# A change to a kernel

A Trainium2 kernel in Tile. Each change is traced through the code before it is run; then its result is given, and at the end why.

## The inputs

From the reference program:

~~~python
D_MODEL = 1024
BATCH = 1
SEQ = 1024
DEPTH = 1
PLE_DIM = 256
MLA_HEADS = 8
QK_NOPE = 64
QK_ROPE = 32
V_HEAD = 64
Q_LORA = 384
KV_LORA = 256
ROPE_THETA = 10000.0
Q_BLOCK = 128
SSM_WIDTH = 512
SSM_GROUP = 16
SSM_GROUPS = SSM_WIDTH // SSM_GROUP
SSM_STATE = 64
DT_MIN = 1e-3
DT_MAX = 1e-1
D_FF = 2816
LN_EPS = 1e-5
RMS_EPS = 1e-6
ALPHA = (2.0 * DEPTH) ** 0.25
BETA = (8.0 * DEPTH) ** -0.25
MLA_WIDTH = MLA_HEADS * V_HEAD
SPLIT_POINTS = (Q_LORA,
                Q_LORA + KV_LORA,
                Q_LORA + KV_LORA + QK_ROPE,
                Q_LORA + KV_LORA + QK_ROPE + SSM_WIDTH,
                Q_LORA + KV_LORA + QK_ROPE + SSM_WIDTH + D_MODEL)
IN_COLS = Q_LORA + KV_LORA + QK_ROPE + SSM_WIDTH + 2 * D_MODEL
kernel_name = "hybrid_mla_s5_macaron_deepnorm_encoder"
_first_inputs = setup_inputs
_narrow_inputs = setup_inputs
~~~

The reference program's inputs, by name, type and shape:

~~~text
x: float32 [1, 1024, 1024]
p: float32 [1, 1, 1024, 256]
ffn1_w1: float32 [1, 1024, 2816]
ffn1_w3: float32 [1, 1024, 2816]
ffn1_w2: float32 [1, 2816, 1024]
ln1_g: float32 [1, 1024]
ln1_b: float32 [1, 1024]
w_in: float32 [1, 1024, 3232]
q_norm_g: float32 [1, 384]
kv_norm_g: float32 [1, 256]
w_uq: float32 [1, 384, 8, 96]
w_uk: float32 [1, 256, 8, 64]
w_uv: float32 [1, 256, 8, 64]
w_o_attn: float32 [1, 512, 1024]
ssm_lam_re_f: float32 [1, 32, 64]
ssm_lam_im_f: float32 [1, 32, 64]
ssm_log_dt_f: float32 [1, 32]
ssm_b_re_f: float32 [1, 32, 64, 16]
ssm_b_im_f: float32 [1, 32, 64, 16]
ssm_c_re_f: float32 [1, 32, 16, 64]
ssm_c_im_f: float32 [1, 32, 16, 64]
ssm_lam_re_b: float32 [1, 32, 64]
ssm_lam_im_b: float32 [1, 32, 64]
ssm_log_dt_b: float32 [1, 32]
ssm_b_re_b: float32 [1, 32, 64, 16]
ssm_b_im_b: float32 [1, 32, 64, 16]
ssm_c_re_b: float32 [1, 32, 16, 64]
ssm_c_im_b: float32 [1, 32, 16, 64]
ssm_d: float32 [1, 32, 16]
w_glu: float32 [1, 512, 512]
w_o_ssm: float32 [1, 512, 1024]
w_out: float32 [1, 1024, 1024]
ln2_g: float32 [1, 1024]
ln2_b: float32 [1, 1024]
ffn2_w1: float32 [1, 1024, 2816]
ffn2_w3: float32 [1, 1024, 2816]
ffn2_w2: float32 [1, 2816, 1024]
ln3_g: float32 [1, 1024]
ln3_b: float32 [1, 1024]
ple_w_proj: float32 [1, 256, 1024]
ple_w_gate: float32 [1, 1024, 1024]
ln4_g: float32 [1, 1024]
ln4_b: float32 [1, 1024]
~~~

## The kernel

This version passes the check below. Parts that the changes do not touch are left out, as marked.

~~~python
from contextlib import ExitStack
from itertools import chain
import concourse.bass as bass
from concourse import mybir
from concourse.masks import make_identity
from concourse._compat import with_exitstack
F32 = mybir.dt.float32
F32R = mybir.dt.float32r
BF16 = mybir.dt.bfloat16
I32 = mybir.dt.int32
AF = mybir.ActivationFunctionType
ALU = mybir.AluOpType
AX = mybir.AxisListType
PSUM = bass.MemoryType.PSUM
DRAM = bass.MemoryType.DRAM
ALPHA = 2.0 ** 0.25
LN_EPS = 1e-5
RMS_EPS = 1e-6
D = 1024
NF = 22
HEADS = 8
SCALE = 96.0 ** -0.5
CH = 3
HB = 3
RAW = 4
NP = NF // 2
DUOS = [(p, min(2, NP - p)) for p in range(0, NP, 2)]
@with_exitstack
def layer_kernel(ctx, tc, A):
    nc = tc.nc
    enter = ctx.enter_context
    V, S, G, PE = nc.vector, nc.scalar, nc.gpsimd, nc.tensor
    cst = enter(tc.tile_pool(name="cst", bufs=1))
    wts = enter(tc.tile_pool(name="wts", bufs=3))
    xts = enter(tc.tile_pool(name="xts", bufs=4))
    sml = enter(tc.tile_pool(name="sml", bufs=4))
    dram = enter(tc.tile_pool(name="dram", bufs=1, space=DRAM))
    pup = enter(tc.tile_pool(name="pup", bufs=2, space=PSUM))
    pdn = enter(tc.tile_pool(name="pdn", bufs=4, space=PSUM))
    idt = cst.tile([128, 128], F32, name="idt")
    make_identity(nc, idt)
    def split(src, hi, lo):
        a = S.activation(hi, src, AF.Copy)
        return a, V.tensor_tensor(out=lo, in0=src, in1=hi.bitcast(F32), op=ALU.subtract)
    def load_raw(src, n=1024, note=None):
        raw = wts.tile([128, n], F32, tag="raw", bufs=RAW, name="raw")
        dma = nc.sync.dma_start(raw, src)
        if note is not None:
            note.append(dma)
        return raw
    def wload(src, tag="u", pool=None, bufs=None, n=1024):
        pool = pool or wts
        raw = load_raw(src, n)
        hi = pool.tile([128, n], F32R, tag=tag if tag == "v" else tag + "h", bufs=bufs, name="whi")
        lo = pool.tile([128, n], F32R, tag=tag if tag == "v" else tag + "l", bufs=bufs, name="wlo")
        split(raw, hi, lo)
        return hi, lo
    def mm3(out, pairs):
        n, last = 0, 3 * len(pairs) - 1
        for (ah, al), (bh, bl) in pairs:
            for a, b in ((ah, bh), (ah, bl), (al, bh)):
                PE.matmul(out, lhsT=a, rhs=b, start=(n == 0), stop=(n == last))
                n += 1
    def xtiles():
        hi = [xts.tile([128, 8, 512], F32R, tag="x", name="xhi") for _ in range(2)]
        lo = [xts.tile([128, 8, 512], F32R, tag="x", name="xlo") for _ in range(2)]
        return hi, lo
    def up(ps, w, xT, h):
        wh, wl = w
        mm3(ps, [((wh[:, k * 128:k * 128 + 128], wl[:, k * 128:k * 128 + 128]),
                  (xT[0][h][:, k, :], xT[1][h][:, k, :])) for k in range(8)])
    def up_pair(ps, ws, xT, h):
        for k in range(8):
            ks = slice(k * 128, k * 128 + 128)
            for p, (wh, wl) in zip(ps, ws):
                for i, (a, b) in enumerate(((wh, xT[0]), (wh, xT[1]), (wl, xT[0]))):
                    PE.matmul(p, lhsT=a[:, ks], rhs=b[h][:, k, :],
                              start=(k == 0 and i == 0), stop=(k == 7 and i == 2))
    def ln_params(t, g, b):
        for i, src in enumerate((g, b)):
            nc.sync.dma_start(t[:, i, :], src.to_broadcast([128, D]))
        return t[:, 0, :], t[:, 1, :]
    def layer_norm(a, sums, gt, bt, pool, out=None):
        nm, sq, v, y, rs = [sml.tile([128, 1], F32, tag=f"ln{i}", name=f"ln{i}") for i in range(5)]
        V.tensor_scalar(out=nm, in0=sums[:, 0:1], scalar1=sums[:, 1:2], scalar2=-1.0 / D,
                        op0=ALU.add, op1=ALU.mult)
        scratch = pool.tile([128, 1024], BF16, tag="s", bufs=2, name="scr")
        S.activation(scratch, a, AF.Square, bias=nm, accum_out=sq)
        V.tensor_scalar(out=v, in0=sq, scalar1=1.0 / D, scalar2=LN_EPS, op0=ALU.mult, op1=ALU.add)
        S.activation(sq, v, AF.Sqrt)
        V.reciprocal(y, sq)
        V.tensor_tensor(out=sq, in0=y, in1=y, op=ALU.mult)
        V.tensor_tensor(out=sq, in0=sq, in1=v, op=ALU.mult)
        V.tensor_scalar(out=sq, in0=sq, scalar1=-0.5, scalar2=1.5, op0=ALU.mult, op1=ALU.add)
        V.tensor_tensor(out=rs, in0=y, in1=sq, op=ALU.mult)
        cs = [slice(0, 1024)] if out is None else [slice(c, c + 512) for c in (0, 512)]
        for c in cs:
            V.scalar_tensor_tensor(out=a[:, c], in0=a[:, c], scalar=nm, in1=gt[:, c], op0=ALU.add, op1=ALU.mult)
        for c in cs:
            V.scalar_tensor_tensor(out=a[:, c], in0=a[:, c], scalar=rs, in1=bt[:, c], op0=ALU.mult, op1=ALU.add)
            if out is not None:
                nc.sync.dma_start(out[:, c], a[:, c])
    def transpose_in(a, j, xT, late):
        hi, lo = xT
        h, c = divmod(j, 4)
        cs = slice(c * 128, c * 128 + 128)
        n = 4 if late else 8
        for k0 in range(0, 8, n):
            t = (pdn if late else pup).tile([128, n * 128], F32, tag="dn" if late else "up", name="tln")
            for k in range(n):
                PE.transpose(t[:, k * 128:k * 128 + 128], a[:, (k0 + k) * 128:(k0 + k) * 128 + 128], idt)
            split(t.rearrange("p (k n) -> p k n", k=n), hi[h][:, k0:k0 + n, cs], lo[h][:, k0:k0 + n, cs])
    def blocks_of(xa, tb, tc_, td):
        a, b = slice(0, 4), slice(4, 8)
        return {1: [t[:, a, :] for t in xa], 2: [t[:, b, :] for t in xa],
                6: [t[:, a, :] for t in tb], 5: [t[:, b, :] for t in tb],
                7: [t[:, a, :] for t in tc_], 3: [t[:, b, :] for t in tc_],
                4: [td[:, a, :], td[:, b, :]]}
    def turned(srcs):
        t = pup.tile([128, 512 * len(srcs)], F32, tag="up", name="tln")
        for i, src in enumerate(srcs):
            for k in range(4):
                PE.transpose(t[:, i * 512 + k * 128:i * 512 + k * 128 + 128], src[:, k * 128:k * 128 + 128], idt)
        return t.rearrange("p (k n) -> p k n", n=128)
    def transpose_blocks(a, j, X):
        (xa, _, tc_, td), c = X, j % 4
        cs = slice(c * 128, c * 128 + 128)
        t = turned((a[j][:, 0:512], a[j][:, 512:1024]))
        if j < 4:
            split(t, xa[0][:, :, cs], xa[1][:, :, cs])
            return
        split(t[:, 0:4, :], td[:, 0:4, cs], td[:, 4:8, cs])
        split(t[:, 4:8, :], tc_[0][:, 4:8, cs], tc_[1][:, 4:8, cs])
    def differences(b11, b21, b12, b22):
        V.tensor_tensor(out=b22, in0=b22, in1=b12, op=ALU.subtract)
        V.tensor_tensor(out=b12, in0=b12, in1=b11, op=ALU.subtract)
        V.tensor_tensor(out=b11, in0=b22, in1=b11, op=ALU.add)
        V.tensor_tensor(out=b21, in0=b21, in1=b11, op=ALU.subtract)
    behind_splits = []
    def norm_in(steps, acc, gt, bt, xT, pool, done=None, lag=3, blocks=False):
        ready = []
        def bring(late):
            j = ready.pop(0)
            if blocks:
                transpose_blocks(acc, j, xT)
            else:
                transpose_in(acc[j], j, xT, late)
            if done:
                done(j)
        def finish(n=8):
            while ready and n:
                bring(True)
                n -= 1
        for j, sums in steps:
            with ExitStack() as after:
                for i in behind_splits:
                    after.enter_context(tc.issue_after(i.ins))
                layer_norm(acc[j], sums, gt, bt, pool)
            ready.append(j)
            if len(ready) > lag and ready[0] < 4:
                bring(False)
        return finish
    def down(acc, hs, ws, first, last):
        for j in range(8):
            sums = sml.tile([128, 2], F32, tag="sums", bufs=8, name="sums")
            for n in range(2):
                js, ns = slice(j * 128, j * 128 + 128), slice(n * 512, n * 512 + 512)
                p = pdn.tile([128, 512], F32, tag="dn", name="pd")
                mm3(p, [((h[0][:, js], h[1][:, js]), (w[0][:, ns], w[1][:, ns]))
                        for h, w in zip(hs, ws)])
                a = acc[j][:, ns]
                if first or last:
                    V.scalar_tensor_tensor(out=a, in0=a, scalar=ALPHA if first else 1.0, in1=p,
                                           op0=ALU.mult, op1=ALU.add,
                                           accum_out=sums[:, n:n + 1] if last else None)
                else:
                    V.tensor_tensor(out=a, in0=a, in1=p, op=ALU.add)
            yield j, sums
    def prod(out, a, b, first):
        n = 0
        for k in range(4):
            ks = slice(k * 128, k * 128 + 128)
            for x, y in ((a[0], b[0]), (a[0], b[1]), (a[1], b[0])):
                PE.matmul(out, lhsT=x[:, ks], rhs=y[:, k, :], start=(first and n == 0), stop=(n == 11),
                          skip_group_check=True)
                n += 1
    def slabs_in(src, p):
        return load_raw(src[p]), load_raw(src[p + NP])
    def sums_of(fp, r1, r2, hl=None):
        l, r = slice(0, 512), slice(512, 1024)
        if hl is None:
            hl = [wts.tile([128, 1024], F32R, tag=t, name=n) for t, n in (("uh", "whi"), ("ul", "wlo"))]
            split(r1, *hl)
        c = fp.tile([128, 1024], F32, tag="v", bufs=4, name="c")
        V.tensor_tensor(out=c[:, r], in0=r2[:, l], in1=r2[:, r], op=ALU.add)
        V.tensor_tensor(out=c[:, l], in0=c[:, r], in1=r1[:, l], op=ALU.subtract)
        sh, sl = [wts.tile([128, 1024], F32R, tag=t, name=n) for t, n in (("uh", "shi"), ("ul", "slo"))]
        split(c, sh, sl)
        V.tensor_tensor(out=r2[:, l], in0=r1[:, l], in1=r2[:, l], op=ALU.subtract)
        th, tl = [fp.tile([128, 1024], F32R, tag="v", bufs=4, name=n) for n in ("thi", "tlo")]
        split(r2, th, tl)
        V.tensor_tensor(out=r1[:, l], in0=r1[:, r], in1=c[:, l], op=ALU.subtract)
        f = fp.tile([128, 1024], F32R, tag="v", bufs=4, name="fhl")
# ... lines 204 to 207 left out
    def plain(B, ws, half, row, s):
        u, g = [pdn.tile([128, 512], F32, tag="dn", name=n) for n in ("pu", "pg")]
        for i, b in enumerate(((B[1], B[2]), (B[4], B[3]))[half]):
            for k in range(4):
                ks = slice(i * 512 + k * 128, i * 512 + k * 128 + 128)
                for o, w in zip((u, g), ws):
                    wh, wl = w[row]
                    for m, (x, y) in enumerate(((wh, 0), (wh, 1), (wl, 0))):
                        PE.matmul(o, lhsT=x[:, ks], rhs=b[y][:, k, :], start=(i == 0 and k == 0 and m == 0),
                                  stop=(i == 1 and k == 3 and m == 2), skip_group_check=True)
            yield
        S.activation(s, u, AF.Silu)
        V.scalar_tensor_tensor(out=s, in0=s, scalar=0.5, in1=g, op0=ALU.mult, op1=ALU.mult)
    def ffn_up(fp, X, w1, w3, hd, first):
        l, r = slice(0, 512), slice(512, 1024)
        def big(name):
            return fp.tile([128, 1024], F32, tag="a", bufs=8, name=name)
        def product(A, B, left, right, d21, begun):
            x, z = begun
            y = pup.tile([128, 512], F32, tag="up", name="py")
            S.activation(left[:, l], x, AF.Copy)
            prod(x, A[6], B[6], False)
            V.tensor_tensor(out=left[:, l], in0=left[:, l], in1=z, op=ALU.add)
            S.activation(left[:, r], x, AF.Copy)
            prod(y, A[5], B[5], True)
            S.activation(right[:, r], y, AF.Copy)
            prod(x, A[7], B[7], False)
            V.tensor_tensor(out=right[:, r], in0=right[:, r], in1=x, op=ALU.add)
            prod(y, A[3], B[3], False)
            V.tensor_tensor(out=left[:, r], in0=left[:, r], in1=y, op=ALU.add)
            prod(x, A[4], B[4], False)
            d21(x)
        def banks():
            return [pdn.tile([128, 512], F32, tag="dn", name=n) for n in ("px", "pz")]
        def start(A, B):
            x, z = banks()
            prod(x, A[1], B[1], True)
            prod(z, A[2], B[2], True)
            return x, z
        def finish(p, s1, s2):
            c1, c2 = big("c1"), big("c2")
            V.tensor_tensor(out=c1[:, l], in0=s1[:, r], in1=s2[:, r], op=ALU.add)
            V.tensor_tensor(out=c1[:, r], in0=c1[:, l], in1=s1[:, l], op=ALU.subtract)
            V.tensor_tensor(out=c2[:, l], in0=s1[:, l], in1=s1[:, r], op=ALU.subtract)
            V.tensor_tensor(out=c2[:, r], in0=s2[:, l], in1=c1[:, r], op=ALU.subtract)
            for i, t in ((1, s1[:, l]), (2, s2[:, l]), (4, s2[:, r]), (5, c1[:, l]), (6, c1[:, r]),
                         (7, c2[:, l]), (3, c2[:, r])):
                nc.sync.dma_start(hd[i - 1][p // 2][:, p % 2, :], t)
        s0, ends = first()
        for p in range(1, NP):
            A1 = sums_of(fp, *slabs_in(w1, p))
            begun = start(A1, X)
            if p == 1:
                ends()
                finish(0, *s0)
            s1, s2 = big("s1"), big("s2")
            product(A1, X, s1, s2, lambda x: S.activation(s2[:, l], x, AF.Silu), begun)
# ... lines 265 to 268 left out
            def times(x):
                V.scalar_tensor_tensor(out=s2[:, l], in0=s2[:, l], scalar=0.5, in1=x, op0=ALU.mult, op1=ALU.mult)
            product(A3, X, e1, e2, times, start(A3, X))
            V.scalar_tensor_tensor(out=s1, in0=s1, scalar=0.5, in1=e1, op0=ALU.mult, op1=ALU.mult)
            V.scalar_tensor_tensor(out=s2[:, r], in0=s2[:, r], scalar=0.5, in1=e2[:, r],
                                   op0=ALU.mult, op1=ALU.mult)
            finish(p, s1, s2)
    def ffn_down(fp, acc, x0, hd, w2, homes, hs):
        W, ends = {}, {}
        sums = [sml.tile([128, 2], F32, tag="sums", bufs=8, name="sums") for _ in range(8)]
        def block(i, q):
            p, n = DUOS[q]
            t, o = (W[i], p) if p < 8 else (ends[i[0]], 3 * i[1] + p - 8)
            return t[:, o:o + n, :]
        def fetch(i):
            if i[0] not in ends:
                ends[i[0]] = homes["end", i[0]]("w2e", F32)
            W[i] = homes[i]("w2w", F32)
            for q in range(len(DUOS)):
                p, n = DUOS[q]
                behind(lambda: nc.sync.dma_start(block(i, q), w2[i[0], i[1]][:, p:p + n, :]))
        def behind(load):
            if hs:
                with tc.issue_after(hs[-1].ins):
                    load()
            else:
                load()
        X = [pdn.tile([128, 512], F32, tag="dn", name="pd") for _ in range(4)]
        follows = {1: 5, 5: 6, 6: 3, 3: 7, 7: 2, 2: 4}
        ahead = None
        def hload(i, q):
            n = DUOS[q][1] * 512
            return load_raw(hd[i - 1][q].rearrange("p a b -> p (a b)")[:, 0:n], n, hs)
        def add(out, j, n, ps, first, last):
            a = acc[j][:, n * 512:n * 512 + 512]
            if first or last:
                V.scalar_tensor_tensor(out=a, in0=a, scalar=ALPHA if first else 1.0, in1=ps, op0=ALU.mult, op1=ALU.add,
                                       accum_out=sums[j][:, n:n + 1] if last else None)
            else:
                V.tensor_tensor(out=a, in0=a, in1=ps, op=ALU.add)
        b11, b12, b21, b22 = (0, 0), (0, 1), (1, 0), (1, 1)
        stages = ((1, 0, True, [(0, 0, True, False)]), (5, 1, True, [(4, 1, True, False)]),
                  (6, 0, False, [(0, 1, True, False)]), (3, 1, False, [(0, 1, False, True)]),
                  (7, 0, False, [(4, 1, False, True)]), (2, 1, True, [(0, 0, False, True)]),
                  (4, 0, False, [(4, 0, True, True)]))
        want = {1: b11, 5: b12, 6: b22, 2: b21}
        right = {1: b11, 5: b11, 6: b11, 3: b22, 7: b12, 2: b21, 4: b11}
        less = {5: (b12, b11), 6: (b22, b11), 7: (b22, b12), 4: (b21, b11)}
        for i, bank, fresh, reads in stages:
            if i == 1:
                fetch(want[i])
            if bank == 1 and fresh:
                yy = [pup.tile([128, 1024], F32, tag="up", name="pdy") for _ in range(2)]
                Y = [t[:, c:c + 512] for t in yy for c in (0, 512)]
            P = Y if bank else X
            held = []
            for q, (p, n) in enumerate(DUOS):
                if q == 0:
                    h = ahead or hload(i, 0)
                else:
                    h = hload(i, q)
                if q == len(DUOS) - 1 and i != 4:
                    ahead = hload(follows[i], 0)
                if q == 2 and i != 4 and follows[i] in want:
                    fetch(want[follows[i]])
                if q == 4 and i in (1, 5):
                    for j in range(4):
                        behind(lambda: nc.sync.dma_start(acc[j + (i == 5) * 4], x0[j + (i == 5) * 4]))
                w = block(right[i], q)
                if i in less:
                    x, y = (block(b, q) for b in less[i])
                    V.tensor_tensor(out=w, in0=x, in1=y, op=ALU.subtract)
                hh, hl = [wts.tile([128, 1024], F32R, tag=t, name=o) for t, o in (("uh", "hh"), ("ul", "hl"))]
                wh, wl = [fp.tile([128, 1024], F32R, tag="v", bufs=4, name=o) for o in ("wh", "wl")]
                split(h[:, 0:n * 512], hh[:, 0:n * 512], hl[:, 0:n * 512])
                last = split(w, *[t[:, 0:n * 512].rearrange("p (a b) -> p a b", a=n) for t in (wh, wl)])
                held.append((p, n, hh, hl, wh, wl))
                if i == 4 and 0 < q < 5:
                    behind_splits[:] = last
                    yield q - 1, sums[q - 1]
                    behind_splits.clear()
                if i == 4 and q == 4:
                    continue
                def part(t, first_p=held[0][0]):
                    for p, n, hh, hl, wh, wl in held:
                        for a in range(n):
                            ts = slice(a * 512 + t * 128, a * 512 + t * 128 + 128)
                            ws = slice(a * 512, a * 512 + 512)
                            for m, (x, y) in enumerate(((hh, wh), (hh, wl), (hl, wh))):
                                PE.matmul(P[t], lhsT=x[:, ts], rhs=y[:, ws], start=(fresh and p + a == 0 and m == 0),
                                          stop=(p + a == NP - 1 and m == 2), skip_group_check=True)
                for t in range(4):
                    part(t)
                    if q == len(DUOS) - 1:
                        for j, nn, first, last in reads:
                            add(None, j + t, nn, P[t], first, last)
                        if i == 4:
                            yield 4 + t, sums[4 + t]
                held = []
    def tok(t):
        return t.rearrange("(p j) d -> j p d", j=8)
    gad = dram.tile([8, 128, 1024], F32, name="gad")
    gbd = dram.tile([8, 128, 1024], F32, name="gbd")
    mbd = dram.tile([8, 128, 1024], F32, name="mbd")
    latd = dram.tile([6, 128, 1024], F32, name="latd")
    rmsd = dram.tile([2, 1, 1024], F32, name="rmsd")
    ud = dram.tile([4, 128, 1024], F32, name="ud")
    zd = dram.tile([4, 128, 1024], F32, name="zd")
    def half(state, h):
        for w, p in zip(*state):
            up(p[:, h * 512:h * 512 + 512], w, x1T, h)
    def begin(jobs):
        state = ([wload(A[src][m]) for src, m, _, _ in jobs],
                 [pup.tile([128, 1024], F32, tag="up", name="pg") for _ in jobs])
        half(state, 0)
        return state
    def project(ev, jobs, state=None):
        state = state or begin(jobs)
        half(state, 1)
        for (_, m, func, dst), p in zip(jobs, state[1]):
            o = ev.tile([128, 1024], F32, tag="ev", bufs=2, name="og")
            S.activation(o, p, func)
            nc.sync.dma_start(dst[m], o)
        return o
    gates = ([("w_gb", m, AF.Sigmoid, gbd) for m in range(8)]
             + [("w_ga", m, AF.Sigmoid, gad) for m in range(8)])
    x1d = dram.tile([8, 128, 1024], F32, name="x1d")
    def xx(name, dt=F32R, shape=(128, 8, 512)):
        return xts.tile(list(shape), dt, tag="x", name=name)
    hd = dram.tile([7, 6, 128, 2, 512], F32, name="hd")
    with tc.tile_pool(name="f1", bufs=1, reuse_waits="tile") as fp:
        def fx(name, dt=F32R, shape=(128, 8, 512)):
            return fp.tile(list(shape), dt, tag="x", bufs=3, name=name)
# ... lines 402 to 404 left out
        def first1():
            ws = []
            for name in ("ffn1_w1", "ffn1_w3"):
                raw = load_raw_tile()
                hl = [wts.tile([128, 1024], F32R, tag=t, name=n) for t, n in (("uh", "whi"), ("ul", "wlo"))]
                ws.append((raw, hl, A[name][0]))
            def part(c):
                for raw, (hi, lo), src in ws:
                    nc.sync.dma_start(raw[:, c], src[:, c])
                    split(raw[:, c], hi[:, c], lo[:, c])
            raws = [[None] * 4, [None] * 4]
            def bring(h, kp):
                raw = raws[h][kp] = fp.tile([128, 2, 512], F32, tag="a", bufs=8, name="rawx")
                for i in range(2):
                    nc.sync.dma_start(raw[:, i], A["xT"][h, :, 2 * kp + i, :])
                return raw
            part(slice(0, 256))
            for kp in range(4):
                raw = bring(0, kp)
                for i in range(2):
                    k = 2 * kp + i
# ... lines 426 to 430 left out
            for kp in range(4):
                bring(1, kp)
            more.append([fp.tile([128, 1024], F32R, tag="v", bufs=4, name=n) for n in ("whi", "wlo")])
            split(r2, *more[1])
# ... lines 435 to 450 left out
            for row, s in ((1, s2), (0, s1)):
                last.append(plain(X1, w, 1, row, s[:, r]))
                next(last[-1]), next(last[-1])
            for _ in last[0]:
# ... lines 455 to 457 left out
            def ends():
                for _ in last[1]:
                    pass
                for kp in range(2):
                    split(raws[0][kp + 2], td[:, 2 * kp:2 * kp + 2], td[:, 2 * kp + 4:2 * kp + 6])
            return (s1, s2), ends
        def load_raw_tile():
            return wts.tile([128, 1024], F32, tag="raw", bufs=RAW, name="raw")
        ffn_up(fp, X1, A["ffn1_w1"], A["ffn1_w3"], hd, first1)
        acc = [fp.tile([128, 1024], F32, tag="a", bufs=8, name="acc") for _ in range(8)]
        homes = {(0, 0): fx, ("end", 0): fx, (0, 1): xx, (1, 1): xx, ("end", 1): xx, (1, 0): xx}
        hs = []
        dn = ffn_down(fp, acc, tok(A["x"]), hd, A["ffn1_w2"], homes, hs)
        def spill(j):
            nc.sync.dma_start(x1d[j], acc[j])
        first = next(dn)
        with tc.issue_after(hs[-8].ins):
            ln = ln_params(fx("ln", F32, (128, 2, 1024)), A["ln1_g"], A["ln1_b"])
        x1T = xtiles()
        finish = norm_in(chain([first], dn), acc, *ln, x1T, fp, spill, 2)
        us = [wload(A["w_u"][m]) if m < 3 else wload(A["w_u"][m], "v", fp, 4) for m in range(4)]
        for h in range(2):
            if h == 0:
                ps = [t[:, c:c + 512] for t in [pup.tile([128, 1024], F32, tag="up", name="pu") for _ in range(2)]
                      for c in (0, 512)]
            else:
                ps = [pdn.tile([128, 512], F32, tag="dn", name="pu") for _ in range(4)]
            for c in (0, 256) if h == 0 else (None,):
                for w, p in zip(us, ps):
                    if c is None:
                        up(p, w, x1T, h)
                    else:
                        mm3(p[:, c:c + 256], [(tuple(t[:, k * 128:k * 128 + 128] for t in w),
                                               tuple(t[0][:, k, c:c + 256] for t in x1T)) for k in range(8)])
            if h == 0:
                finish()
            for m, p in enumerate(ps):
                o = fp.tile([128, 512], F32, tag="s", bufs=2, name="ou")
                S.activation(o, p, AF.Copy)
                nc.sync.dma_start(ud[m][:, h * 512:h * 512 + 512], o)
    def latents(ev, tp):
        ones = tp.tile([128, 1], F32, name="ones")
        V.memset(ones, 1.0)
        def t(i, shape=(128, 512)):
            return tp.tile(list(shape), F32, tag=("WTr", "WTi", "M")[i], bufs=2, name="r")
        def squares(i, m0, n):
            tot = [t(0), t(0)]
            for m in range(m0, m0 + n):
                o = project(ev, [("w_lat", m, AF.Copy, latd)])
                for h in range(2):
                    sq = tot[h] if m == m0 else t(1)
                    S.activation(sq, o[:, h * 512:h * 512 + 512], AF.Square)
                    if m > m0:
                        last = V.tensor_tensor(out=tot[h], in0=tot[h], in1=sq, op=ALU.add)
            return tot, last
        def roots(i, n, tot):
            p = pdn.tile([128, 512], F32, tag="dn", name="pms")
            for j in range(8):
                PE.matmul(p[:, j:j + 1], lhsT=tot[j // 4][:, j % 4 * 128:j % 4 * 128 + 128], rhs=ones,
                          start=True, stop=True)
            v, s, y = [sml.tile([128, 8], F32, tag=f"rms{k}", bufs=2, name="rms") for k in range(3)]
            V.tensor_scalar(out=v, in0=p[:, 0:8], scalar1=1.0 / (128 * n), scalar2=RMS_EPS,
                            op0=ALU.mult, op1=ALU.add)
            S.activation(s, v, AF.Sqrt)
            V.reciprocal(y, s)
            V.tensor_tensor(out=s, in0=y, in1=y, op=ALU.mult)
            V.tensor_tensor(out=s, in0=s, in1=v, op=ALU.mult)
            V.tensor_scalar(out=s, in0=s, scalar1=-0.5, scalar2=1.5, op0=ALU.mult, op1=ALU.add)
            V.tensor_tensor(out=y, in0=y, in1=s, op=ALU.mult)
            nc.sync.dma_start(rmsd[i].rearrange("a (j p) -> p (a j)", j=8), y)
        q, _ = squares(0, 0, 3)
        kv, last = squares(1, 3, 2)
        roots(0, 3, q)
        project(ev, [("w_lat", 5, AF.Copy, latd)])
        roots(1, 2, kv)
        return last
    def attention(ap, ssm_out, second):
        Ps, qs, vts, pts, wq = {}, {}, {}, {}, []
        ap.tile([128, 1024], F32, tag="P", bufs=3, name="P0")
        tab = ap.tile([128, 1024], F32, name="tab")
        kt = [[ap.tile([128, 1024], F32R, name=f"k{e}{i}") for i in range(2)] for e in range(2)]
        nc.sync.dma_start(tab, A["rope"])
        odd = dict(nope=slice(64, 128), plain=slice(32, 64), swap=slice(0, 32), both=slice(0, 64), rows=slice(0, 128))
        even = dict(nope=slice(0, 64), plain=slice(64, 96), swap=slice(96, 128), both=slice(64, 128), rows=slice(0, 96))
        kr = load_raw(latd[5])
        G.tensor_tensor(out=kr, in0=kr, in1=tab, op=ALU.mult)
        for e, R in enumerate((even, odd)):
            r = R["plain"]
# ... lines 546 to 549 left out
        def values(hd):
            w = wload(A["w_uv"][hd // 4], n=512)
            vt = bp.tile([128, 8, 512], F32R, tag="vt", bufs=1, name="vt")
            for j in range(8):
                p = pdn.tile([128, 512], F32, tag="dn", name="pv")
                js = slice(j * 128, j * 128 + 128)
                mm3(p[:, 0:256], [((ckv[k][0][:, js], ckv[k][1][:, js]),
                                   tuple(t[:, k * 256:k * 256 + 256] for t in w)) for k in range(2)])
                v4 = vt[:, j, :].rearrange("p (a b c) -> p a b c", a=2, b=4)
                split(p[:, 0:256].rearrange("p (a b c) -> p a b c", a=2, b=2),
                      v4[:, :, 0:4:3, :], v4[:, :, 1:3, :])
            vts[hd // 4] = vt
        def keys(pr):
            w = wload(A["w_uk"][pr], n=256)
            for h in range(2):
                sl = slice(h * 512, h * 512 + 512)
                p = pdn.tile([128, 512], F32, tag="dn", name="pk")
                mm3(p, [(tuple(t[:, k * 128:k * 128 + 128] for t in w),
                         (ckv[k][0][:, sl], ckv[k][1][:, sl])) for k in range(2)])
                for R, d in ((even, kt[0]), (odd, kt[1])):
                    r = R["nope"]
                    split(p[r], d[0][r, sl], d[1][r, sl])
        def queries(hd, h):
            e = hd % 2
            R = (even, odd)[e]
            if h == 0:
                wq[:] = wload(A["w_uq"][hd], n=384)
                qs[hd] = [ap.tile([128, 1024], F32R, tag=t, bufs=2, name=t) for t in ("qh", "ql")]
# ... lines 578 to 582 left out
            p = pdn.tile([128, 512], F32, tag="dn", name="pq")
            mm3(p, [(tuple(t[:, k * 128:k * 128 + 128] for t in wq),
                     (cq[k][0][:, sl], cq[k][1][:, sl])) for k in range(3)])
            t = ap.tile([128, 512], F32, tag="qt", bufs=2, name="qt")
            n, b, r = R["nope"], R["both"], R["plain"]
            S.activation(t[b], p[b], AF.Copy)
            split(p[n], qh[n], ql[n])
            G.tensor_tensor(out=t[b], in0=t[b], in1=tab[b, sl], op=ALU.mult)
            V.tensor_tensor(out=t[r], in0=t[r], in1=t[R["swap"]], op=ALU.add)
            S.activation(qh[r], t[r], AF.Copy)
            G.tensor_tensor(out=ql[r], in0=t[r], in1=qh[r].bitcast(F32), op=ALU.subtract)
        def weights(i):
# ... lines 595 to 599 left out
            p = pup.tile([128, 1024], F32, tag="up", name="ps")
# ... lines 601 to 603 left out
            mx = sml.tile([128, 1], F32, tag="mx", name="mx")
            sm = sml.tile([128, 1], F32, tag="sm", name="sm")
            V.reduce_max(mx, p, axis=AX.X)
            V.tensor_scalar(out=mx, in0=mx, scalar1=-SCALE, scalar2=None, op0=ALU.mult)
            P = ap.tile([128, 1024], F32, tag="P", bufs=3, name="P")
# ... lines 609 to 612 left out
        def turn(i):
            P = Ps.pop(i)
            if i % 2 == 0:
                where = [("pt0", "pt1"), ("ps0", "ps1")][i % 4 // 2], ("pt0", "pt1")
                pts[i // 2] = [[bp.tile([128, 4, 256], F32R, tag=tag, name="pt", bufs=2 if tag[1] == "t" else 1)
                                for tag in tags] for tags in where]
            cs = slice((i % 2) * 128, (i % 2) * 128 + 128)
            for q in range(2):
                tp = pdn.tile([128, 512], F32, tag="dn", name="tpp")
                for k in range(4):
                    PE.transpose(tp[:, k * 128:k * 128 + 128],
                                 P[:, (q * 4 + k) * 128:(q * 4 + k) * 128 + 128], idt)
                h, l = pts[i // 2][q]
                split(tp.rearrange("p (k n) -> p k n", k=4), h[:, :, cs], l[:, :, cs])
        def mix(i):
            hd, n = divmod(i, 4)
            pr, e = divmod(hd, 2)
            vt, pt = vts[hd // 4], pts.pop(i)
            p = pdn.tile([128, 512], F32, tag="dn", name="pov")
            c0 = (pr % 2) * 256 + e * 128
            for k in range(8):
                for b in range(2):
                    PE.matmul(p[:, 0:256], lhsT=vt[:, k, c0:c0 + 128], rhs=pt[k // 4][b][:, k % 4, :],
                              start=(k == 0 and b == 0), stop=(k == 7 and b == 1))
            o = ap.tile([128, 256], F32, tag="o", bufs=2, name="o")
            r, x = (slice(0, 64), slice(64, 128)) if e == 0 else (slice(64, 128), slice(0, 64))
            S.activation(o[r], p[x, 0:256], AF.Copy)
            V.tensor_tensor(out=o[r], in0=o[r], in1=p[r, 0:256], op=ALU.add)
            cs = slice(n * 256, n * 256 + 256)
            S.activation(Oh[r, pr, cs], o[r], AF.Copy)
            G.tensor_tensor(out=Ol[r, pr, cs], in0=o[r], in1=Oh[r, pr, cs].bitcast(F32), op=ALU.subtract)
        def ahead(i):
            hd, n = divmod(i, 8)
            if i < 64:
                if i and i % 16 == 0:
                    keys(hd // 2)
                weights(i)
                for h in range(2):
                    b = i + 7 - 3 * h
                    if b % 8 == 0 and 0 < b < 64:
                        queries(b // 8, h)
        keys(0)
# ... lines 655 to 664 left out
        Oh, Ol = [xts.tile([128, 4, 1024], F32R, tag="x", name="mx") for _ in range(2)]
# ... lines 666 to 674 left out
                values(4)
            ahead(2 * u + 5)
        return Oh, Ol
    def slab4(w, i):
        return [tuple(t[:, (i * 4 + k) * 128:(i * 4 + k) * 128 + 128] for t in w) for k in range(4)]
    aside, left = ExitStack(), ExitStack()
    pool = lambda stack, name, **kw: stack.enter_context(
        tc.tile_pool(name=name, bufs=1, reuse_waits="tile", **kw))
    sp = pool(left, "s5")
    s5p = pool(left, "s5p")
    step = s5_branch(tc, A, ud, zd, sp, s5p, dram, pdn, idt)
    next(step)
    step.send(latents(sp, s5p))
    for t in range(8):
        if t:
            next(step)
        for _ in range(1 if t in (0, 7) else 2):
            project(sp, [gates.pop(0)])
    job = [gates.pop(0)]
    begun = begin(job)
    last = next(step)
    with tc.issue_after(last.ins):
        project(sp, job, begun)
        project(sp, gates)
    zh, zl = [xts.tile([128, 4, 1024], F32R, tag="x", name="zs") for _ in range(2)]
    for m in range(4):
        for h in range(2):
            cs = slice(h * 512, h * 512 + 512)
            t = s5p.tile([128, 512], F32, tag=("c_re", "c_im", "bb_re", "bb_im", "T1r", "T1i", "Wr", "Wi")[2 * m + h],
                         name="zi")
            nc.sync.dma_start(t, zd[m][:, cs])
            split(t, zh[:, m, cs], zl[:, m, cs])
    left.close()
    ckp, shs = pool(aside, "ckp", side="right"), ExitStack()
    shp = pool(shs, "shp", side="right")
    sh, sl_ = [shp.tile([128, 4, 1024], F32R, name=n) for n in ("sh", "sl")]
    with tc.tile_pool(name="s5z", bufs=1, reuse_waits="tile") as zp:
        gq = zp.tile([128, 5], F32, name="gq")
# ... lines 713 to 715 left out
        for m in range(4):
            z = zp.tile([128, 1024], F32, tag="zT", bufs=4, name="zT")
            nc.sync.dma_start(z, zd[m])
            zT.append(z)
        lat, rstd = {}, {}
        for i, ms in ((1, (3, 4)), (0, (0, 1, 2))):
            r = zp.tile([128, 1024], F32, tag="rms", bufs=2, name="rms")
            nc.sync.dma_start(r, rmsd[i].to_broadcast([128, 1024]))
            for m in ms:
                lat[m] = zp.tile([128, 1024], F32, tag="lat", bufs=5, name="lat")
                nc.sync.dma_start(lat[m], latd[m])
                rstd[m] = r
        for m in range(4):
            w = wg[m // 2]
            p = pup.tile([128, 1024], F32, tag="up", name="pglu")
            for h in range(2):
                cs = slice(h * 512, h * 512 + 512)
                mm3(p[:, cs], [(wk, (zh[:, k, cs], zl[:, k, cs])) for k, wk in enumerate(slab4(w, m % 2))])
                s = zp.tile([128, 512], F32, tag="sg", bufs=2, name="sg")
# ... lines 735 to 737 left out
        ca, cb = [xts.tile([128, 4, 1024], F32R, tag="x", name="mx") for _ in range(2)]
        ckl = ckp.tile([128, 2, 1024], F32R, name="ckl")
        cq = [(ca[:, k, :], cb[:, k, :]) for k in range(3)]
        ckv = [(ca[:, 3, :], ckl[:, 0, :]), (cb[:, 3, :], ckl[:, 1, :])]
        for i in (3, 4, 0, 1, 2):
# ... lines 743 to 745 left out
            split(lat[i], hi, lo)
    gt = []
    def ssm_out(ms):
        for mm in ms:
            w = wload(A["w_o_ssm"][mm])
            for m in (2 * mm, 2 * mm + 1):
                if m % 4 == 0:
                    gt[:] = [xts.tile([128, 4, 1024], F32, tag="x", name="gb")]
                    for i in range(4):
                        nc.sync.dma_start(gt[0][:, i, :], gbd[m + i])
                o = gt[0][:, m % 4, :]
                p = pup.tile([128, 1024], F32, tag="up", name="pyb")
                for h in range(2):
# ... lines 759 to 761 left out
                nc.sync.dma_start(mbd[m], o)
    mp = pool(left, "mla")
    def second():
        shs.close()
        return pool(aside, "mlb", side="right")
    Oh, Ol = attention(mp, ssm_out, second)
    left.close()
    aside.close()
    x2d = dram.tile([8, 128, 1024], F32, name="x2d")
    fa = enter(tc.tile_pool(name="fa", bufs=1, reuse_waits="tile"))
    with tc.tile_pool(name="f2", bufs=1, reuse_waits="tile") as fp:
        acc = [fa.tile([128, 1024], F32, tag="a", bufs=8, name="acc") for _ in range(8)]
        for j in range(8):
            nc.sync.dma_start(acc[j], x1d[j])
        gt, bt = ln_params(fp.tile([128, 2, 1024], F32, name="ln"), A["ln2_g"], A["ln2_b"])
        mg = []
        def merge(m, w, hs, ws):
            ws.append(wload(A["w_out"][m], "d", fp, CH))
            if m % 4 == 0:
                mg[:] = [xts.tile([128, 4, 1024], F32, tag="x", name="mg") for _ in range(2)]
# ... lines 782 to 785 left out
            hh = fp.tile([128, 1024], F32R, tag="hh", bufs=HB, name="mh")
            hl = fp.tile([128, 1024], F32R, tag="hl", bufs=HB, name="ml")
            hs.append((hh, hl))
            p = pup.tile([128, 1024], F32, tag="up", name="pya")
            for h in range(2):
                sl = slice(h * 512, h * 512 + 512)
                mm3(p[:, sl], [(wk, (Oh[:, k, sl], Ol[:, k, sl])) for k, wk in enumerate(slab4(w, m % 2))])
                t = fp.tile([128, 512], F32, tag="s", bufs=2, name="mt")
# ... lines 794 to 796 left out
        def mix():
            todo = None
            for c0, c1 in ((0, 2), (2, 5), (5, 8)):
# ... lines 800 to 804 left out
                if todo:
                    for step in down(acc, *todo, c0 == 2, False):
                        pass
                todo = hs, ws
            yield from down(acc, *todo, False, True)
        steps = mix()
        first = next(steps)
        xa, tb = [[xx(n + e) for e in "hl"] for n in ("xa", "tb")]
        X2 = [xa, tb, None, None]
        def store(j):
            nc.sync.dma_start(x2d[j], acc[j])
        finish = norm_in(chain([first], steps), acc, gt, bt, X2, fp, store, 3, True)
    fb = enter(tc.tile_pool(name="fb", bufs=1, reuse_waits="tile"))
    class Both:
        def tile(self, *args, **kw):
            return (fa if kw.get("tag") == "a" else fb).tile(*args, **kw)
    def x16(name, dt=F32R, shape=(128, 8, 512)):
        return fb.tile(list(shape), dt, tag="x", bufs=3, name=name)
    fp = Both()
    X2[2:] = [[x16("tch"), x16("tcl")], x16("td")]
    X2b = blocks_of(*X2)
    def first2():
        l, r = slice(0, 512), slice(512, 1024)
        w = [[None, None], [None, None]]
        for row, i, name in ((0, 0, "ffn2_w1"), (0, 1, "ffn2_w3"), (1, 0, "ffn2_w1"), (1, 1, "ffn2_w3")):
            if row and i:
                hl = [fp.tile([128, 1024], F32R, tag="v", bufs=4, name=n) for n in ("whi", "wlo")]
# ... lines 832 to 835 left out
        s1, s2 = [wts.tile([128, 1024], F32, tag="raw", bufs=RAW, name="raw") for _ in range(2)]
        for _ in plain(X2b, w, 0, 0, s1[:, l]):
            pass
        finish(2)
        for _ in plain(X2b, w, 0, 1, s2[:, l]):
            finish(2)
        cs = [slice(c * 128, c * 128 + 128) for c in range(4)]
        c, last = 0, []
        for row, s in ((1, s2), (0, s1)):
            last.append(plain(X2b, w, 1, row, s[:, r]))
            for _ in range(2):
                next(last[-1])
                differences(acc[c][:, l], acc[c][:, r], acc[c + 4][:, l], acc[c + 4][:, r])
                t = turned((acc[c][:, l], acc[c + 4][:, l]))
                split(t, tb[0][:, :, cs[c]], tb[1][:, :, cs[c]])
                c += 1
# ... lines 852 to 855 left out
        for c in (0, 2):
            t = turned((acc[c + 4][:, r], acc[c + 5][:, r]))
            for i in range(2):
                split(t[:, 4 * i:4 * i + 4], tch[:, 0:4, cs[c + i]], tcl[:, 0:4, cs[c + i]])
        def ends():
            for _ in last[1]:
                pass
            td = X2[3]
            for c in (0, 2):
                t = turned((acc[c][:, r], acc[c + 1][:, r]))
                for i in range(2):
                    split(t[:, 4 * i:4 * i + 4], td[:, 0:4, cs[c + i]], td[:, 4:8, cs[c + i]])
        return (s1, s2), ends
    ffn_up(fp, X2b, A["ffn2_w1"], A["ffn2_w3"], hd, first2)
    acc = [fa.tile([128, 1024], F32, tag="a", bufs=8, name="acc") for _ in range(8)]
    hs = []
    dn = ffn_down(fp, acc, x2d, hd, A["ffn2_w2"], {(0, 0): xx, ("end", 0): xx, (0, 1): xx, (1, 1): xx,
                                               ("end", 1): x16, (1, 0): x16}, hs)
    first = next(dn)
    with tc.issue_after(hs[-8].ins):
        gt, bt = ln_params(x16("ln", F32, (128, 2, 1024)), A["ln3_g"], A["ln3_b"])
    x3T = [[f(n) for _ in range(2)] for f, n in ((xx, "xhi"), (x16, "xlo"))]
    finish = norm_in(chain([first], dn), acc, gt, bt, x3T, fp, lag=2)
    gt, bt = ln_params(x16("ln", F32, (128, 2, 1024)), A["ln4_g"], A["ln4_b"])
    pq = xx("pq", F32R, (128, 4, 1024))
    pT = []
    for k in range(2):
        split(load_raw(A["pT"][k]), pq[:, 2 * k, :], pq[:, 2 * k + 1, :])
        pT.append((pq[:, 2 * k, :], pq[:, 2 * k + 1, :]))
    sums4 = []
    wq = xx("wq", F32R, (128, 4, 1024))
    for n in range(2):
        ns = slice(n * 512, n * 512 + 512)
        def extra(i, src):
            if n == 0:
                hl = [fp.tile([128, 1024], F32R, tag="v", bufs=4, name=m) for m in ("whi", "wlo")]
            else:
                hl = [wq[:, 2 * i + e, :] for e in range(2)]
            split(load_raw(src), *hl)
            return hl
        wg = [extra(0, A["ple_w_gate"][n, i]) if i > 2 else wload(A["ple_w_gate"][n, i]) for i in range(4)]
        wp = extra(1, A["ple_w_proj"][n])
        for j in range(8):
            if n == 0 and j == 4:
                finish()
            h, c = divmod(j, 4)
            cs, js = slice(c * 128, c * 128 + 128), slice(j * 128, j * 128 + 128)
            p = pdn.tile([128, 512], F32, tag="dn", name="pgate")
# ... lines 904 to 906 left out
            q = pdn.tile([128, 512], F32, tag="dn", name="pproj")
            mm3(q, [((pT[k][0][:, js], pT[k][1][:, js]),
                     tuple(w[:, k * 512:k * 512 + 512] for w in wp)) for k in range(2)])
            s = fp.tile([128, 512], F32, tag="s", bufs=2, name="gs")
            S.activation(s, p, AF.Sigmoid)
            V.tensor_tensor(out=s, in0=s, in1=q, op=ALU.mult)
            if n == 0:
                sums4.append(sml.tile([128, 2], F32, tag="sums", bufs=8, name="sums4"))
            V.scalar_tensor_tensor(out=acc[j][:, ns], in0=acc[j][:, ns], scalar=ALPHA, in1=s,
                                   op0=ALU.mult, op1=ALU.add, accum_out=sums4[j][:, n:n + 1])
            if n == 1:
# ... lines 918 to 923 left out
MAGIC = 12582912.0
def s5_branch(tc, A, ud, zd, keep, pool, dram, pdn, idt):
    nc = tc.nc
    V, S, G, PE = nc.vector, nc.scalar, nc.gpsimd, nc.tensor
    MUL, ADD, SUB = ALU.mult, ALU.add, ALU.subtract
    def tile(shape, tag, bufs=1, dt=F32):
        return pool.tile([128] + shape, dt, tag=tag, bufs=bufs, name=tag)
    def load(name, shape):
        t = tile(shape, name)
        nc.sync.dma_start(t, A[name])
        return t
    slots, room = {}, []
    def t32(name):
        if name not in slots:
            if not room:
                t = tile([16, 32], ("t2", "t3", "Xr")[len(slots) // 16])
                room.extend(t[:, i, :] for i in range(16))
            slots[name] = room.pop()
        return slots[name]
    def tt(out, a, b, op, eng=G):
        eng.tensor_tensor(out=out, in0=a, in1=b, op=op)
    def ts(out, a, s1, op0, s2=None, op1=None, eng=G):
        if op1 is None:
            eng.tensor_scalar(out=out, in0=a, scalar1=s1, scalar2=None, op0=op0)
        else:
            eng.tensor_scalar(out=out, in0=a, scalar1=s1, scalar2=s2, op0=op0, op1=op1)
    def stt(out, a, s, b, op0, op1, eng=G):
        if eng is V:
            V.scalar_tensor_tensor(out=out, in0=a, scalar=s, in1=b, op0=op0, op1=op1)
            return
        w = pool.tile([128, 32], F32, tag="w", bufs=2, name="w")
        G.tensor_scalar(out=w, in0=a, scalar1=s, scalar2=None, op0=op0)
        G.tensor_tensor(out=out, in0=w, in1=b, op=op1)
    def horner(out, x, coef, eng=G):
        ts(out, x, coef[-1], MUL, eng=eng)
        for c in coef[-2::-1]:
            stt(out, out, c, x, ADD, MUL, eng)
    def exp(out, x):
        q, r, p, z = t32("eq"), t32("er"), t32("ep"), t32("ez")
        ei = pool.tile([128, 32], I32, tag="ei", bufs=1, name="ei")
# ... lines 964 to 975 left out
    def floor_half(out, x):
        ts(out, x, 0.5, MUL, -0.25, ADD)
        ts(out, out, MAGIC, ADD)
        ts(out, out, MAGIC, SUB)
# ... lines 980 to 1006 left out
    def cmul(outr, outi, a, b, tmp, eng=G):
        tt(outr, a[0], b[0], MUL, eng)
        tt(tmp, a[1], b[1], MUL, eng)
        tt(outr, outr, tmp, SUB, eng)
        tt(outi, a[0], b[1], MUL, eng)
        tt(tmp, a[1], b[0], MUL, eng)
        tt(outi, outi, tmp, ADD, eng)
    cr, ci = load("c_re", [32, 16]), load("c_im", [32, 16])
    br, bi = tile([32, 16], "bb_re"), tile([32, 16], "bb_im")
    PV = [tile([32, 8], f"PV{i}") for i in range(2)]
    PW = [tile([32, 8], f"PW{i}") for i in range(2)]
# ... lines 1018 to 1048 left out
    def bc(t, n):
        return t[:, :, None].to_broadcast([128, 32, n])
    bigs = {V: tile([32, 16], "v1"), G: tile([32, 16], "v2")}
    def tmp(n, eng=G):
        return bigs[eng][:, :, 0:n]
# ... lines 1054 to 1074 left out
    def normed(a, b):
        tt(x3, a, a, MUL)
        tt(x4, b, b, MUL)
        tt(x3, x3, x4, ADD)
        ts(x3, x3, -0.5, MUL, 1.5, ADD)
        tt(a, a, x3, MUL)
        tt(b, b, x3, MUL)
# ... lines 1082 to 1101 left out
    kd = dram.tile([8, 64, 240], F32, name="kd")
    def gen(t):
        ss = slice(4 * t, 4 * t + 4)
        B4 = [128, 4, 8, 16]
        def x(a):
            return a[:, ss, :, None].to_broadcast(B4)
        def y(a):
            return a[:, ss, None, :].to_broadcast(B4)
# ... lines 1110 to 1119 left out
        WT = []
        for w, tag in ((Wr, "WTr"), (Wi, "WTi")):
            ps = pdn.tile([128, 512], F32, tag="dn", name="pw")
# ... lines 1123 to 1132 left out
        pk = pdn.tile([128, 512], F32, tag="dn", name="pkx")
# ... lines 1134 to 1137 left out
        K = tile([240], "K")
# ... lines 1139 to 1145 left out
        M = tile([4, 128], "M", 2)
# ... lines 1147 to 1149 left out
        C_, S_ = tile([4, 8, 16], "Cw"), tile([4, 8, 16], "Sw")
        with tc.issue_after(tie.ins) if t == 0 else ExitStack():
            cmul(C_, S_, (x(T2[0]), x(T2[1])), (y(T1[0]), y(T1[1])), g2, V)
        CS = [o.rearrange("p s a b -> p s (a b)") for o in (C_, S_)]
        return Vf, WT, M, CS
    def scan(t, ops):
        Vf, WT, M, (C_, S_) = ops
        E = []
        for i in range(2):
            e = pdn.tile([128, 512], F32, tag="dn", name="pe")
# ... lines 1160 to 1176 left out
        X = x1, x3 = tile([4, 128], "Xr"), tile([4, 128], "Xi")
# ... lines 1178 to 1190 left out
    def read_out(t, ops, X):
        Vf, _, M, _ = ops
        yp = pdn.tile([128, 512], F32, tag="dn", name="py")
# ... lines 1194 to 1204 left out
    U = keep.tile([128, 32, 128], F32, name="U")
# ... lines 1206 to 1212 left out
    for t in range(8):
        X = scan(t, ops)
        nxt = gen(t + 1) if t < 7 else None
        yield
        last = read_out(t, ops, X)
        ops = nxt
    yield last
def pack(inputs):
# ... lines 1221 to 1223 left out
    def slab(w):
        k, m = w.shape
        return w.reshape(k // 128, 128, m // 128, 128).transpose(2, 1, 0, 3).reshape(m // 128, 128, k)
    def slab2(w):
        t = slab(w)
        m, _, k = t.shape
        return t.reshape(m // 2, 2, 128, k).transpose(0, 2, 1, 3).reshape(m // 2, 128, 2 * k)
    def rows2(w):
        k, n = w.shape
        return w.reshape(k // 256, 2, 128, n).transpose(0, 2, 1, 3).reshape(k // 256, 128, 2 * n)
# ... lines 1234 to 1267 left out
    def lanes(name):
        return np.stack([a[f"ssm_{name}_f"][0], a[f"ssm_{name}_b"][0]])
# ... lines 1270 to 1278 left out
    out["eye16"] = np.tile(np.eye(16, dtype=np.float32), (8, 1))
# ... lines 1280 to 1287 left out
def kernel(**inputs):
# ... lines 1289 to 1293 left out
    for name, a in pack(inputs).items():
        arrays[f"in_{name}_dram"] = a
        aps[name] = nc.dram_tensor(f"in_{name}_dram", a.shape, mybir.dt.from_np(a.dtype),
                                   kind="ExternalInput").ap()
    aps["out"] = nc.dram_tensor("out_0_dram", (1024, 1024), F32, kind="ExternalOutput").ap()
# ... lines 1299 to 1303 left out
~~~

## The check

Each version is built for the chip and then run in the instruction-level simulator with its race detector on. The run must end, and the outputs must be finite and agree with the reference within bounds. A version can fail by a data race, a semaphore race, a deadlock, NaN or inf, wrong values, a read of memory that it has not written, or a refusal by the build. The simulator fills memory that was never written with NaN and refuses most reads of bytes that still belong to an earlier tile. Tile gives a tile its slot at its first write; tiles of one tag take their slots in the order in which the code first writes them, while other ready work may be reordered; a deadlock over slots is found when the kernel is built.

## Change 1, to the kernel above

~~~diff
--- before.py
+++ after.py
@@ -137,8 +137,8 @@
         V.tensor_tensor(out=b11, in0=b22, in1=b11, op=ALU.add)
         V.tensor_tensor(out=b21, in0=b21, in1=b11, op=ALU.subtract)
     behind_splits = []
-    def norm_in(steps, acc, gt, bt, xT, pool, done=None, lag=3, blocks=False):
-        ready = []
+    def norm_in(steps, acc, gt, bt, xT, pool, done=None, lag=3, blocks=False, hold=False):
+        ready, left = [], []
         def bring(late):
             j = ready.pop(0)
             if blocks:
@@ -147,11 +147,18 @@
                 transpose_in(acc[j], j, xT, late)
             if done:
                 done(j)
-        def finish(n=8):
+        def finish(n=8, late=True):
+            while left and late:
+                j, sums = left.pop(0)
+                layer_norm(acc[j], sums, gt, bt, pool)
+                ready.append(j)
             while ready and n:
                 bring(True)
                 n -= 1
         for j, sums in steps:
+            if hold and j > 3:
+                left.append((j, sums))
+                continue
             with ExitStack() as after:
                 for i in behind_splits:
                     after.enter_context(tc.issue_after(i.ins))
@@ -474,7 +481,7 @@
         with tc.issue_after(hs[-8].ins):
             ln = ln_params(fx("ln", F32, (128, 2, 1024)), A["ln1_g"], A["ln1_b"])
         x1T = xtiles()
-        finish = norm_in(chain([first], dn), acc, *ln, x1T, fp, spill, 2)
+        finish = norm_in(chain([first], dn), acc, *ln, x1T, fp, spill, 2, hold=True)
         us = [wload(A["w_u"][m]) if m < 3 else wload(A["w_u"][m], "v", fp, 4) for m in range(4)]
         for h in range(2):
             if h == 0:
@@ -483,6 +490,8 @@
             else:
                 ps = [pdn.tile([128, 512], F32, tag="dn", name="pu") for _ in range(4)]
             for c in (0, 256) if h == 0 else (None,):
+                if c == 256:
+                    finish(late=False)
                 for w, p in zip(us, ps):
                     if c is None:
                         up(p, w, x1T, h)
@@ -524,13 +533,19 @@
             V.tensor_tensor(out=s, in0=s, in1=v, op=ALU.mult)
             V.tensor_scalar(out=s, in0=s, scalar1=-0.5, scalar2=1.5, op0=ALU.mult, op1=ALU.add)
             V.tensor_tensor(out=y, in0=y, in1=s, op=ALU.mult)
-            nc.sync.dma_start(rmsd[i].rearrange("a (j p) -> p (a j)", j=8), y)
+            def store():
+                q = pdn.tile([128, 512], F32, tag="dn", name="prs")
+                PE.transpose(q[0:8, 0:128], y, idt)
+                o = sp.tile([8, 128], F32, tag="ev", bufs=2, name="or")
+                S.activation(o, q[0:8, 0:128], AF.Copy)
+                nc.sync.dma_start(rmsd[i].rearrange("a (j p) -> (a j) p", j=8), o)
+            return store
         q, _ = squares(0, 0, 3)
         kv, last = squares(1, 3, 2)
-        roots(0, 3, q)
+        stores = [roots(0, 3, q)]
         project(ev, [("w_lat", 5, AF.Copy, latd)])
-        roots(1, 2, kv)
-        return last
+        stores.append(roots(1, 2, kv))
+        return last, stores
     def attention(ap, ssm_out, second):
         Ps, qs, vts, pts, wq = {}, {}, {}, {}, []
         ap.tile([128, 1024], F32, tag="P", bufs=3, name="P0")
@@ -684,12 +699,15 @@
     s5p = pool(left, "s5p")
     step = s5_branch(tc, A, ud, zd, sp, s5p, dram, pdn, idt)
     next(step)
-    step.send(latents(sp, s5p))
+    last, stores = latents(sp, s5p)
+    step.send(last)
     for t in range(8):
         if t:
             next(step)
         for _ in range(1 if t in (0, 7) else 2):
             project(sp, [gates.pop(0)])
+        while stores:
+            stores.pop(0)()
     job = [gates.pop(0)]
     begun = begin(job)
     last = next(step)
~~~

### Trace

1. The diff by hunk.
   - `norm_in` gains `hold` and a local list `left`.
   - `finish` gains `late` and a loop that normalises the held blocks.
   - The step loop diverts `j > 3` when `hold` is set.
   - FFN1's `norm_in` call passes `hold=True`.
   - The `w_u` loop calls `finish(late=False)` before its second column half. This touches `x1T`, `acc`, tag "dn" in `pdn` and, through `done`, `x1d`.
   - `roots` replaces its DMA by a deferred `store`: a PE transpose into a "dn" bank, a ScalarE copy into an "ev" tile of `sp`, then a DMA to `rmsd`.
   - `latents` returns `(last, stores)`. The caller unpacks it and runs both stores in trip t=0.

2. Are token blocks transposed before the matmuls that read them? FFN1 has lag 2.
   - j=0 and j=1 only fill `ready`. At j=2 the length is 3, so block 0 is brought; at j=3 block 1 is brought. `ready` is then [2, 3], and j=4..7 go to `left`.
   - Pass c=0 reads `t[0][:, k, 0:256]`. Those columns come from `cs = slice(c * 128, ...)` for blocks 0 and 1, both written.
   - `finish(late=False)` skips `left` and brings 2 and 3, which write columns 256:512. Pass c=256 reads 256:512.
   - After both passes, `finish()` normalises 4..7 and brings them into `hi[1]`, `lo[1]`. The h=1 pass reads these afterwards.
   Every column is written before its first read.

3. Does the generator still run to its end? The `continue` stays inside `for j, sums in steps`, so `chain([first], dn)` is exhausted. Stage 4's adds for tokens 4..7 precede `yield 4 + t`, so `acc[4..7]` and both sum columns have their writers before the held norms. The eight "sums" tiles sit in `bufs=8`. The next allocation under that tag is in the later `down`, after `finish()`, so no new "sums" tile is asked for while a sum is held.

4. PSUM slots at the new transposes. Could they starve?
   - In pass c=0 the two "up" slots hold the four `pu` halves. The old placement took "up" for blocks 2 and 3 before those tiles existed. The new calls use `bring(True)`, so `transpose_in` takes `pdn`, tag "dn", with n=4: two [128,512] tiles per block, four in all.
   - The "dn" slots previously held `X`, whose last readers are stage 4's adds, emitted before the generator ended.
   - Each new tile is read by its `split` on ScalarE and VectorE and by nothing else. The held blocks then take eight more, and `ps` for h=1 takes four after that.
   No reader of a "dn" tile depends on a later "dn" tile, so there is no cycle.

5. Do the transposes disturb the open accumulation? Each `pu` half is one bank. The c=0 groups all stop before the transposes, which write other banks. The c=256 group's start clears bits over its own bank. The Trainium skill's PSUM page says the start clears bits and not data, so the finished columns 0:256 survive.

6. `x1T` slots and SBUF reuse. `hi[0]`, `lo[0]`, `hi[1]`, `lo[1]` are still first written in that order. The blocks 2 and 3 writes to `hi[0]` follow c=0 matmuls reading other columns; even if treated as a dependency, it runs from earlier to later code. Tag "s" alternates `scr` (2048 bytes) and `ou` (2048 bytes), and all scratch uses of the held norms precede the first `ou`. `ln` parameters remain in an "x" tile of `fp`, with no later "x" tile requested in that pool. `done` spills each block from `bring`, so all eight rows of `x1d` are written.

7. Does `behind_splits` matter to held norms? It is cleared after each of the first four yields, so tokens 4..7 had no such edge before either. They lose nothing. The other `norm_in` calls leave `hold` false, so `left` is empty and `finish(2)` acts as it did.

8. Names in `store`. `q`, `o` are local to it; `i` and `y` are bound per call of `roots`, so the two closures differ. `sp` is assigned in the enclosing function before `latents(sp, s5p)` runs. The list `left` in `norm_in` shadows the outer `ExitStack` only within that function.

9. The transpose itself. `y` is [128, 8] float32 and `idt` is [128, 128] float32, so `in.T @ identity` gives [8, 128], matching `q[0:8, 0:128]`. ScalarE reads PSUM partitions 0..7 into an [8, 128] tile at the same partitions, and the DMA reads only SBUF. The output is 4-byte, so the narrow-output hazard does not arise. Only the eight written rows are read, so unwritten rows of the bank and of the "ev" slot never matter.

10. Is the layout the same? Before, `y[p, j]` went to offset j·128+p of `rmsd[i]`. Now `o[j, p]` equals `y[p, j]`, and `"a (j p) -> (a j) p"` sends row j, column p to j·128+p. For example y[5, 3] lands at 389 either way. With a of size 1 the merge of a and j is a single stride of 128.

11. Lifetimes across the deferral. `y` uses tag "rms2" with `bufs=2`, and exactly two calls are made, so the first survives until its store. "ev" has two slots; the tile is [8,128], smaller than the [128,1024] slot. Its predecessors' readers are squares and DMAs already emitted. In sequence the t=0 gate output, store 0 and store 1 reuse slots as earlier DMAs finish.

12. "dn" slots at the stores. They fall after `scan(0)` and `gen(1)`, before `read_out(0)`. Parts of `scan` and `gen` after their "dn" allocations are left out, so when those banks are evacuated is not fully visible. What crosses the yield by the printed returns is `Vf`, `WT`, `M`, `CS` and `X`; `M`, `CS` and `X` are SBUF tiles, and `K` is a separate SBUF tile. A bank held across the yield is not shown.

13. Does `step.send` still get its instruction? `latents` returns the last `tensor_tensor` first, and the caller sends just that. `tie.ins` therefore remains an instruction. `rmsd` is read later through `rmsd[i].to_broadcast`, after both stores are emitted in t=0, and `stores` is emptied there, so Tile records the DRAM write before the read.

14. Weighing. No printed line yields a fault. The riskiest new access is c=0 starting with only two token blocks ready; `t[0][:, k, c:c + 256]` limits it to exactly those. The second is the [8,128] store, closed by the matching offset j·128+p. The remaining doubt lies in omitted `gen` and `scan` lines. The forecast is a pass.

Verdict before the run: it passes the check (chance of passing: 87 in 100).

### Result

The version passed the check. It also gave the right result on a Trainium2 chip.

## Why change 1 passed

A near version deadlocked:

~~~text
DeadlockException: Deadlock detected!
Tile raw_5596 (needed by I-5597, InstDMACopy from kernel.py::47) is waiting for a slot of tag 'raw' (without tag= or offset=, a tile's tag is its name) of pool 'wts' (bufs=4); all of that tag's slots are held by raw_5346, raw_5406, raw_5470, raw_5536.
Tile whi_5348 (needed by I-5350, InstActivation from kernel.py::43) is waiting for a slot of tag 'uh' of pool 'wts' (bufs=3); all of that tag's slots are held by whi_4553, whi_4559, whi_4565.
Tile tln_4673 (needed by I-4674, InstMatmult from kernel.py::111) is waiting for a slot of tag 'up' of pool 'pup' (bufs=2); all of that tag's slots are held by pu_4575, pu_4576.
[cut]
~~~

From that version to this one:

~~~diff
--- before.py
+++ after.py
@@ -154,5 +154,5 @@
                 ready.append(j)
             while ready and n:
-                bring(late)
+                bring(True)
                 n -= 1
         for j, sums in steps:
~~~

The riskiest place is `finish(late=False)` between the two column passes. At that point `ps` holds both "up" slots of `pup` (`bufs=2`) as its two [128, 1024] "pu" tiles. They are read only by `S.activation(o, p, AF.Copy)`, which the code writes after the c=256 pass, and that pass needs blocks 2 and 3 transposed.

`bring(True)` keeps this right. `transpose_in` takes `pdn`, tag "dn", when `late` is true, and those four slots turn over through `split` without any "up" tile.

The near version called `bring(late)`, so `finish(late=False)` became `bring(False)` and asked for an "up" tile. The message names it: `tln_4673`, needed by I-4674, a matmult, waits on 'up', held by `pu_4575` and `pu_4576`. Their release needs columns 256:512, which need that transpose: a cycle. The waits of `whi_5348` and `raw_5596` are likely queued behind it, since the 'uh' slots are held by weight tiles that likely belong to `us`, still to be read by the c=256 pass.

The rule comes from the code's pool sizes and the message. Before the change, blocks 2 and 3 also used "up", but inside `norm_in`, before `ps` existed.

The trace in hindsight. The forecast was right. Step 4 decided it: the two "up" slots hold the `pu` halves, while `bring(True)` moves the transposes of blocks 2 and 3 to "dn", four tiles in all. Step 2 gave the column coverage it relies on. Step 12 rested on left-out lines of `gen` and `scan`; the pass settles that the "dn" slots do not deadlock at the two stores. The chip run also settles that the deferred `rmsd` layout gives the right result there.

To carry over. When a PSUM transpose is moved between two accumulation passes, check which pool tag its flag selects and whether all that tag's slots are held by accumulators whose evacuation depends on that transpose.
